# A change to a kernel

A Trainium2 kernel in Tile. Each change is traced through the code before it is run; then its result is given, and at the end why.

## The inputs

From the reference program:

~~~python
D_MODEL = 1024
BATCH = 1
SEQ = 512
DEPTH = 2
N_MIXERS = 4
EPS = 1e-6
Q_BLOCK = 128
D_FF = 4 * D_MODEL
DSA_HEADS = 8
DSA_HEAD_DIM = D_MODEL // DSA_HEADS
IDX_HEADS = 8
IDX_DIM = 64
TOPK_MAX = 256
DSA_IN = 3 * D_MODEL + IDX_HEADS * IDX_DIM + IDX_DIM + IDX_HEADS
CONV_WIDTH = 31
MLA_HEADS = 16
MLA_Q_LORA = 384
MLA_KV_LORA = 256
MLA_NOPE = 64
MLA_ROPE = 32
MLA_V = 64
ROPE_THETA = 10000.0
MLA_IN = MLA_Q_LORA + MLA_KV_LORA + MLA_ROPE
GDN_HEADS = 8
GDN_DK = 128
GDN_DV = 128
GDN_CONV = 4
GDN_CHUNK = 64
GDN_HK = GDN_HEADS * GDN_DK
GDN_HV = GDN_HEADS * GDN_DV
GDN_IN = 2 * GDN_HK + 2 * GDN_HV + 2 * GDN_HEADS
_first_inputs = first_inputs
_narrow_inputs = first_inputs
N_EVEN = (DEPTH + 1) // 2
N_ODD = DEPTH // 2
NORM_EPS = 1e-6
RG_WIDTH = D_MODEL
RG_HEADS = 8
RG_HEAD_DIM = RG_WIDTH // RG_HEADS
RG_CONV = 4
RG_C = 8.0
RG_CONV_LEFT = 2
SC_WIDTH = D_MODEL
SC_CONV = 3
SC_CONV_LEFT = 1
EVEN_IN = 2 * RG_WIDTH + 4 * SC_WIDTH
EVEN_MIX = RG_WIDTH + SC_WIDTH
def setup_inputs(seed=0):
    out = dict(first_inputs(seed))
    for name, value in second_inputs(seed + 1).items():
        if name != "x":
            out[name + "_2"] = value
    return out
def setup_inputs(seed=0):
    import zlib
    import numpy as np
    out = dict(_drawn_inputs(seed))
    spreads = {}
    factors = {'even_norm_post_2': 2.693,
     'rg_conv_b_2': 8.0,
     'rg_gate_b_2': 8.0,
     'odd_norm_post_2': 3.616,
     'gla_norm_g_2': 3.165}
    for name, (base, spread) in spreads.items():
        noise = np.random.default_rng([zlib.crc32(name.encode()), seed]).standard_normal(out[name].shape)
        drawn = base * np.exp(spread * noise) if base else spread * noise
        out[name] = __import__('jax').numpy.asarray(drawn.astype(out[name].dtype))
    for name, factor in factors.items():
        out[name] = (out[name] * factor).astype(out[name].dtype)
    return out
~~~

## The kernel

This version passes the check below. Parts that the changes do not touch are left out, as marked.

~~~python
from contextlib import ExitStack
import concourse.bass as bass
import concourse.tile as tile
from concourse import mybir
from concourse._compat import with_exitstack
F32 = mybir.dt.float32
F32R = mybir.dt.float32r
U32 = mybir.dt.uint32
AF = mybir.ActivationFunctionType
ALU = mybir.AluOpType
PSUM = bass.MemoryType.PSUM
P = 128
NT = 512
KD = 8
# ... lines 15 to 38 left out
def tile_model(ctx, tc, xT, wall, gwall, vecs, wglr, wdw, dft, out, taps=None):
# ... lines 40 to 44 left out
    const = ctx.enter_context(tc.tile_pool(name="const", bufs=1))
    stage = ctx.enter_context(tc.tile_pool(name="stage", bufs=1))
    ring = ctx.enter_context(tc.tile_pool(name="ring", bufs=1))
    big = ctx.enter_context(tc.tile_pool(name="big", bufs=1))
    ps = ctx.enter_context(tc.tile_pool(name="ps", bufs=1, space=PSUM))
    R = 3
    PAIRS = 2
    RGH, XAB, DCH, HDH, TKH = 0.7, 6, 1.0, 2.0, 1.5
    def psum(tag, name):
        n = {"mm": 3, "a": 2, "b": 2, "c": 1}[tag]
        return ps.tile([P, NT], F32, tag=tag, name=name, bufs=n)
    st = {"split": 0, "dma": 0, "lo": dve, "own": None, "credit": 0.0, "rot": 0}
# ... lines 57 to 60 left out
            t = stage.tile([P, 2048], F32, tag="stg", name="stg", bufs=PAIRS)
# ... lines 62 to 68 left out
    def split_to(i):
        while st["split"] <= min(i, 2 * NPAIR - 1):
# ... lines 71 to 77 left out
            eng = st["lo"]
# ... lines 79 to 89 left out
    bg = []
    def step(n=1.0):
        if n == "all":
            for g in list(bg):
                try:
                    next(g)
                except StopIteration:
                    bg.remove(g)
            return
        st["credit"] += n
        while st["credit"] >= 1.0 and bg:
            st["credit"] -= 1.0
            g = bg.pop(0)
            try:
                next(g)
                bg.insert(st["rot"] if len(bg) >= st["rot"] else len(bg), g)
            except StopIteration:
                st["credit"] += 1.0
        if not bg:
            st["credit"] = 0.0
    def drain():
        while bg:
            step()
    def mac(o, hi, lo, k, w, xh, xl, first, last, ns=slice(0, NT)):
        pe.matmul(o, lhsT=hi[:, w], rhs=xh[:, k, ns], start=first, stop=False)
        pe.matmul(o, lhsT=hi[:, w], rhs=xl[:, k, ns], start=False, stop=False)
        pe.matmul(o, lhsT=lo[:, w], rhs=xh[:, k, ns], start=False, stop=last)
    def chunk(o, xh, xl, hook=0, wt=None, ks=range(KD)):
        hi, lo = wt or weights()
        for k in ks:
            mac(o, hi, lo, k, slice(k * P, (k + 1) * P), xh, xl, k == 0, k == KD - 1)
            if k % 2 and hook:
# ... lines 122 to 136 stand in the diff
            else:
                last.append((k, hi, lo))
        for n in range(8):
            for k, hi, lo in last:
                mac(outs[n], hi, lo, k, slice(n * P, (n + 1) * P), xh, xl, False, k == KD - 1)
    vec = const.tile([P, NVEC], F32, name="vec")
    nc.sync.dma_start(vec, vecs)
    def V(name, i=0, n=1):
        o = VEC[name] + i
        return vec[:, o:o + n]
    warm = const.tile([P, 1], F32, name="warm")
    dve.memset(warm, 0.0)
    act.activation(warm, warm, AF.Copy)
    h = big.tile([P, KD, NT], F32, name="h")
    XH = big.tile([P, KD, NT], F32R, name="XH")
    XL = big.tile([P, KD, NT], F32R, name="XL")
# ... lines 153 to 157 left out
    ident = const.tile([P, P], F32, name="ident")
    dve.memset(ident, 1.0)
    pool.affine_select(ident, ident, pattern=[[-1, P]], compare_op=ALU.is_equal, fill=0.0, base=0, channel_multiplier=1)
    onesc = const.tile([P, 1], F32, name="onesc")
    dve.memset(onesc, 1.0 / 1024)
# ... lines 163 to 165 left out
    rs = const.tile([P, NT], F32, name="rs")
    rs2 = const.tile([P, NT], F32, name="rs2")
    sacc = const.tile([P, NT], F32, name="sacc")
    sacc2 = const.tile([P, NT], F32, name="sacc2")
    tmp_pool = [None]
    def tmp(name="t"):
        return tmp_pool[0].tile([P, NT], F32, tag="t", name=name, bufs=tmp_pool[1])
    def operand(k, g):
        act.activation(XH[:, k, :], h[:, k, :], AF.Copy, scale=g)
        dve.scalar_tensor_tensor(XL[:, k, :], h[:, k, :], g, XH[:, k, :].bitcast(F32), op0=ALU.mult, op1=ALU.subtract)
    def add_sq(k, src, acc, scale=1.0):
        if k == 0:
            act.activation(acc, src, AF.Square, scale=scale)
        else:
            t = tmp("sq")
            act.activation(t, src, AF.Square, scale=scale)
            pool.tensor_tensor(out=acc, in0=acc, in1=t, op=ALU.add)
    def prime(func):
        act.activation(warm, warm, func)
    def means(m, acc, col, scale_col):
        for j in range(4):
            for a, src in enumerate(acc):
                pe.matmul(m[:, col + j:col + j + 1], lhsT=src[:, j * P:(j + 1) * P], rhs=scale_col, start=a == 0, stop=a == len(acc) - 1)
    def spread(dst, cols):
        b = psum("c", "spread")
        for j in range(4):
            pe.matmul(b[:, j * P:(j + 1) * P], lhsT=cols[:, j:j + 1].to_broadcast([P, P]), rhs=ident, start=True, stop=True)
        act.activation(dst, b, AF.Copy)
    def small(name):
        return const.tile([P, 4], F32, tag="small", name=name, bufs=6)
    def rsqrt_cols(dst, src):
        s = small("sd")
        n = src.shape[-1]
# ... lines 199 to 211 stand in the diff
    def split(dh, dl, src):
        act.activation(dh, src, AF.Copy)
        dve.tensor_tensor(out=dl, in0=src, in1=dh, op=ALU.subtract)
    def tap(name, src):
        if name in taps:
            nc.sync.dma_start(taps[name], src)
    with ExitStack() as d1:
        dp = d1.enter_context(tc.tile_pool(name="dsa", bufs=1))
        tmp_pool[:] = [dp, 5]
        kT = dp.tile([P, 8, NT], F32, name="kT")
        vS = dp.tile([P, 4, 1024], F32, name="vS")
# ... lines 223 to 230 left out
        for k in range(KD):
            operand(k, V("gmix", k))
            if k == 1:
                split_to(0)
        for k in range(KD):
            add_sq(k, h[:, k, :], sacc)
# ... lines 237 to 243 left out
        first = [psum("mm", "kiwi")]
        chunk(first[0], XH, XL)
        for m in range(4):
            first.append(psum("mm" if m < 2 else "a", "qi"))
# ... lines 248 to 254 stand in the diff
        def prep():
            yield
            act.activation(rT, rc, AF.Copy)
            pt = psum("a", "wiT")
            for j in range(4):
                pe.transpose(pt[:, j * P:(j + 1) * P], kw[:, j * P:(j + 1) * P], ident)
            act.activation(wiT, pt.rearrange("p (j c) -> p j c", j=4)[:, :, 64:72], AF.Copy, scale=8 ** -0.5 * 64 ** -0.5)
# ... lines 262 to 265 left out
            d = tmp("kid")
            dve.tensor_tensor(out=d[0:64], in0=kw[0:64], in1=mu[0:64], op=ALU.subtract)
            sq = tmp("kisq")
# ... lines 269 to 273 left out
            sd = tmp("kisd")
            act.activation(sd[0:64], va[0:64], AF.Sqrt, bias=eps[0:64])
            ri = tmp("kiri")
            dve.reciprocal(ri[0:64], sd[0:64])
            dve.tensor_tensor(out=d[0:64], in0=d[0:64], in1=ri[0:64], op=ALU.mult)
            dve.tensor_scalar(kiT[0:64], d[0:64], V("ikg")[0:64], V("ikb")[0:64], op0=ALU.mult, op1=ALU.add)
# ... lines 280 to 309 left out
        bg.extend(index(j) for j in range(1, 4))
# ... lines 311 to 314 left out
        for g in range(2):
            acc = [psum("mm", "v0"), psum("mm", "v1"), psum("a", "v2"), psum("a", "v3")]
# ... lines 317 to 330 left out
        drain()
# ... lines 332 to 337 left out
        def attend():
            units = [(hd, j) for hd in range(8) for j in range(4)]
            live = {}
            onow = {}
            def logits(u):
                hd, j = u
# ... lines 344 to 354 left out
                ri = ap.tile([P, 1], F32, tag="ri", name="ri", bufs=4)
# ... lines 356 to 359 left out
            def transp(u):
                hd, j = u
# ... lines 362 to 368 left out
            def pv(u):
                hd, j = u
# ... lines 371 to 391 left out
        for m in range(8):
            o = psum("mm", "q")
            chunk(o, XH, XL, hook=2 if m else 0)
            q = dp.tile([P, NT], F32, tag="q", name="q", bufs=3)
            dve.tensor_tensor(out=q, in0=o, in1=rs, op=ALU.mult)
            qh[m] = q
            if m == 0:
                bg.append(attend())
        part = []
        for i in range(3):
            o = psum("mm", "wo")
            wt = weights(2 - i)
            chunk(o, OH, OL, hook=2, wt=wt, ks=range(KD - 2))
            part.append((o, wt))
        for o, wt in part:
            chunk(o, OH, OL, hook=0, wt=wt, ks=range(KD - 2, KD - 1))
        drain()
        for m in range(8):
            if m < 3:
                o, wt = part[m]
                chunk(o, OH, OL, wt=wt, ks=range(KD - 1, KD))
                split_to(cur[0] + m)
            else:
                o = psum("mm", "wo")
                chunk(o, OH, OL)
# ... lines 417 to 423 stand in the diff
            UH = mp.tile([P, KD, NT], F32R, name="UH")
            UL = mp.tile([P, KD, NT], F32R, name="UL")
            acc = mp.tile([P, KD, NT], F32, name="acc")
            for g in range(4):
                for m in range(8):
# ... lines 429 to 435 stand in the diff
                    u = tmp("u")
                    dve.tensor_tensor(out=u, in0=r, in1=r, op=ALU.mult)
                    act.activation(UH[:, m, :], u, AF.Copy)
                    pool.tensor_tensor(out=UL[:, m, :], in0=u, in1=UH[:, m, :], op=ALU.subtract)
                for m in range(8):
                    o = psum("mm", "w2")
                    chunk(o, UH, UL)
                    a = acc[:, m, :]
                    if g == 0:
                        act.activation(a, o, AF.Copy)
                    elif g < 3:
                        dve.tensor_tensor(out=a, in0=o, in1=a, op=ALU.add)
                    else:
                        t = tmp("y")
# ... lines 450 to 457 stand in the diff
        tmp_pool[:] = [cp, 6]
        YH = cp.tile([P, KD, NT], F32R, name="YH")
        YL = cp.tile([P, KD, NT], F32R, name="YL")
        y = cp.tile([P, KD, NT], F32, name="y")
# ... lines 462 to 469 left out
        sS = cp.tile([P, NT], F32, name="sS")
        E1 = cp.tile([P, NT], F32, name="E1")
        dsum = cp.tile([P, NT], F32, name="dsum")
# ... lines 473 to 486 stand in the diff
            eng = dve if last else pool
            if m == 0:
                act.activation(dsum, ym, AF.Copy)
                act.activation(sacc, ym, AF.Square)
            else:
                eng.tensor_tensor(out=dsum, in0=dsum, in1=ym, op=ALU.add)
                t = tmp("sq")
                act.activation(t, ym, AF.Square)
                eng.tensor_tensor(out=sacc, in0=sacc, in1=t, op=ALU.add)
        def conv(m, u):
            yield
            t = psum("b", "uT")
            for b in range(4):
                pe.transpose(t[:, b * P:(b + 1) * P], u[:, b * P:(b + 1) * P], ident)
            uT = cp.tile([P, NT], F32, tag="uT", name="uT", bufs=1)
            act.activation(uT, t, AF.Copy)
# ... lines 503 to 510 left out
            for i in range(2):
                for j in range(2):
                    q = cp.tile([NF, NT], F32, tag="pq", name="pq", bufs=6)
                    w = Wf[j][:, m * P:(m + 1) * P][:, None, :].to_broadcast([NF, 4, P])
# ... lines 515 to 517 left out
            dve.tensor_tensor(out=pr[0, 1], in0=pr[0, 1], in1=pr[1, 0], op=ALU.add)
# ... lines 519 to 523 left out
            for b in range(4):
                bb = slice(b * P, (b + 1) * P)
                pe.matmul(o[:, bb], lhsT=pr[0, 0][:, bb], rhs=inv[0], start=True, stop=False)
                pe.matmul(o[:, bb], lhsT=pr[0, 1][:, bb], rhs=inv[1], start=False, stop=True)
            act.activation(y[:, m, :], o, AF.Identity, bias=V("bdw", m))
            yield
            if m < 4:
                if m == 1:
                    pool.tensor_tensor(out=sS, in0=y[:, 0, :], in1=y[:, 1, :], op=ALU.add)
                elif m > 1:
                    pool.tensor_tensor(out=sS, in0=sS, in1=y[:, m, :], op=ALU.add)
                if m == 3:
# ... lines 536 to 539 left out
                    act.activation(sS, c, AF.Copy)
                    for q in range(4):
                        centre(q)
                        yield
            else:
# ... lines 545 to 568 stand in the diff
        means(c1, [dsum], 0, onesc)
        means(c1, [sacc], 4, onesc)
        e1, v = small("e1"), small("v")
        act.activation(e1, c1[:, 0:4], AF.Copy)
        dve.tensor_tensor(out=v, in0=e1, in1=e1, op=ALU.mult)
        dve.tensor_tensor(out=v, in0=c1[:, 4:8], in1=v, op=ALU.subtract)
        rsqrt_cols(rc, v)
        prime(AF.Sigmoid)
        dve.tensor_tensor(out=e1, in0=e1, in1=rc, op=ALU.mult)
# ... lines 578 to 594 stand in the diff
        for m in range(8):
            add_sq(m, h[:, m, :], sacc)
    tap("h3", h)
    gfe = const.tile([P, 8], F32, name="gfe")
    dve.tensor_tensor(out=gfe, in0=V("gfin", 0, 8), in1=V("epre", 0, 8), op=ALU.mult)
    def after_last(m):
# ... lines 601 to 607 stand in the diff
        tmp_pool[:] = [ep, 6]
        sz = ep.tile([P, KD, NT], F32, name="sz")
        yb = ep.tile([P, KD, NT], F32, name="yb")
# ... lines 611 to 614 left out
        gp = e2.enter_context(tc.tile_pool(name="rg", bufs=1))
        def softplus_neg():
            lam = V("rlam", 0, 16)
            al = gp.tile([P, 16], F32, name="al")
            act.activation(al, lam, AF.Abs)
            ex = gp.tile([P, 16], F32, name="ex")
            act.activation(ex, al, AF.Exp, scale=-1.0)
            de = gp.tile([P, 16], F32, name="de")
            dve.tensor_scalar(de, ex, 2.0, None, op0=ALU.add)
            dve.reciprocal(de, de)
            s = gp.tile([P, 16], F32, name="s1")
            dve.tensor_tensor(out=s, in0=ex, in1=de, op=ALU.mult)
            s2 = gp.tile([P, 16], F32, name="s2")
            dve.tensor_tensor(out=s2, in0=s, in1=s, op=ALU.mult)
            pl = gp.tile([P, 16], F32, name="pl")
            dve.memset(pl, 1.0 / 19)
            for n in (17, 15, 13, 11, 9, 7, 5, 3, 1):
                dve.tensor_tensor(out=pl, in0=pl, in1=s2, op=ALU.mult)
                dve.tensor_scalar(pl, pl, 1.0 / n, None, op0=ALU.add)
            dve.tensor_tensor(out=pl, in0=pl, in1=s, op=ALU.mult)
            mn = gp.tile([P, 16], F32, name="mn")
            dve.tensor_scalar(mn, lam, -1.0, 0.0, op0=ALU.mult, op1=ALU.max)
# ... lines 637 to 643 stand in the diff
            rsqrt_cols(rc, m[:, 0:4])
            t, r2 = small("t"), small("r2")
            dve.tensor_tensor(out=t, in0=rc, in1=rc, op=ALU.mult)
# ... lines 647 to 653 stand in the diff
        def gate_split():
            t = gw.pop("st")
            wh = gp.tile([P, 1024], F32R, tag="gwh", name="gwh", bufs=1)
            wl = gp.tile([P, 1024], F32R, tag="gwl", name="gwl", bufs=1)
            act.activation(wh, t, AF.Copy)
            pool.tensor_tensor(out=wl, in0=t, in1=wh, op=ALU.subtract)
            gw["w"] = (wh, wl)
        def gate_load(g):
            t = gp.tile([P, 1024], F32, tag="gst", name="gst", bufs=1)
            nc.sync.dma_start(t, gwall[g])
            gw["st"] = t
        def rg(m):
            while m not in xas:
                yield
            xa = xas.pop(m)
            u = gp.tile([P, NT], F32, tag="ua", name="ua", bufs=2)
            w0 = VEC["rcw"] + m * 4
            dve.tensor_scalar(u, xa[:, 0:NT], vec[:, w0:w0 + 1], V("rcb", m), op0=ALU.mult, op1=ALU.add)
            for k in range(1, 4):
                dve.scalar_tensor_tensor(u, xa[:, k:k + NT], vec[:, w0 + k:w0 + k + 1], u, op0=ALU.mult, op1=ALU.add)
            yield
# ... lines 675 to 680 stand in the diff
            wh, wl = gw["w"]
            for d in range(2):
                for g in range(2):
                    q = (m % 2) * 4 + d * 2 + g
                    w = slice(q * P, (q + 1) * P)
# ... lines 686 to 689 left out
                    s = gp.tile([P, NT], F32, tag="ri", name="ri", bufs=5)
                    act.activation(s, o, AF.Sigmoid, bias=V("rgb", m * 4 + d * 2 + g))
# ... lines 692 to 697 left out
            while m not in zas:
                yield
            sg = tmp("sg")
            act.activation(sg, sz[:, m, :], AF.Sigmoid)
            pool.tensor_tensor(out=sz[:, m, :], in0=sz[:, m, :], in1=sg, op=ALU.mult)
            th, aa, hs = [], [], []
            for d in range(2):
                t = gp.tile([P, NT], F32, tag="th", name="th", bufs=2)
                act.activation(t, si[d, 0], AF.Tanh, scale=cx[:, 2 * m + d:2 * m + d + 1])
                th.append(t)
                pool.tensor_tensor(out=si[d, 1], in0=si[d, 1], in1=u, op=ALU.mult)
            yield
            for d in range(2):
                a = gp.tile([P, NT], F32, tag="aa", name="aa", bufs=2)
                act.activation(a, si[d, 0], AF.Exp, scale=ncx[:, 2 * m + d:2 * m + d + 1])
                act.activation(si[d, 0], a, AF.Square)
                dve.scalar_tensor_tensor(th[d], si[d, 0], 1.0, th[d], op0=ALU.add, op1=ALU.mult)
                aa.append(a)
            yield
            for d in range(2):
                act.activation(th[d], th[d], AF.Sqrt)
                dve.tensor_tensor(out=th[d], in0=si[d, 1], in1=th[d], op=ALU.mult)
                hh = gp.tile([P, NT], F32, tag="hh", name="hh", bufs=2)
                if d == 0:
                    dve.tensor_tensor_scan(hh, aa[d], th[d], 0.0, op0=ALU.mult, op1=ALU.add)
                else:
                    dve.tensor_tensor_scan(hh[:, ::-1], aa[d][:, ::-1], th[d][:, ::-1], 0.0, op0=ALU.mult, op1=ALU.add)
                hs.append(hh)
                yield
            pool.tensor_tensor(out=hs[0], in0=hs[0], in1=hs[1], op=ALU.add)
            pool.tensor_tensor(out=sz[:, m, :], in0=sz[:, m, :], in1=hs[0], op=ALU.mult)
            yield
        gate_load(0)
# ... lines 731 to 746 stand in the diff
            pool.memset(xa[:, 0:2], 0.0)
            pool.memset(xa[:, NT + 2:], 0.0)
            dve.tensor_tensor(out=xa[:, 2:NT + 2], in0=o, in1=rs2, op=ALU.mult)
            xas[m] = xa
            bg.append(rg(m))
        def do_za(m):
            o = psum("mm", "za")
            chunk(o, XH, XL, hook=RGH)
            dve.tensor_tensor(out=sz[:, m, :], in0=o, in1=rs2, op=ALU.mult)
            zas.add(m)
        for kind, m in XZ:
            (do_xa if kind == "x" else do_za)(m)
        for m in range(8):
            o = psum("mm", "gc")
            chunk(o, XH, XL, hook=RGH)
            gcs = tmp("gc")
            act.activation(gcs, o, AF.Copy)
            o = psum("mm", "xb")
            chunk(o, XH, XL, hook=RGH)
            pr = tmp("gx")
# ... lines 767 to 780 left out
            o = psum("mm", "zb")
            chunk(o, XH, XL, hook=RGH)
            z = tmp("zb")
            dve.tensor_tensor(out=z, in0=o, in1=rs2, op=ALU.mult)
            sg = tmp("sg")
            act.activation(sg, z, AF.Sigmoid)
            dve.tensor_tensor(out=cv, in0=cv, in1=z, op=ALU.mult)
            dve.tensor_tensor(out=cv, in0=cv, in1=sg, op=ALU.mult)
            dve.scalar_tensor_tensor(h[:, m, :], h[:, m, :], V("gfin", m), rs, op0=ALU.mult, op1=ALU.mult)
        drain()
# ... lines 791 to 796 left out
        for k in range(KD):
            split(XH[:, k, :], XL[:, k, :], yb[:, k, :])
        acc = yb
        for m in range(8):
            o = psum("mm", "wob")
            chunk(o, XH, XL)
            act.activation(acc[:, m, :], o, AF.Copy)
            split(BH[:, m, :], BL[:, m, :], sz[:, m, :])
        for m in range(8):
            o = psum("mm", "woa")
# ... lines 807 to 820 stand in the diff
        tmp_pool[:] = [op, 6]
        e2 = ExitStack()
        gp = e2.enter_context(tc.tile_pool(name="gla", bufs=1))
# ... lines 824 to 835 stand in the diff
        Sm = []
        for d in range(2):
            mf = gp.tile([P, P], F32, name=f"mf{d}")
# ... lines 839 to 841 left out
            mk.append(mf.bitcast(U32)[:, None, :].to_broadcast([P, 4, P]))
            t = gp.tile([P, 4, P], F32, name=f"Sm{d}")
            pool.memset(t, 0.0)
# ... lines 845 to 861 stand in the diff
        qs = 128 ** -0.5
        def decay(hd):
            la, ex, C = {}, {}, {}
            for d in range(2):
                z = psum("b", "z")
                r0 = 32 * d
                pe.matmul(z, lhsT=wgl[r0:r0 + 16, hd * P:(hd + 1) * P], rhs=lrT[r0:r0 + 16, :], start=True, stop=True)
                b = V("bgl", d * 4 + hd)
                az = tmp("az")
                act.activation(az, z, AF.Abs, bias=b)
                act.activation(az, az, AF.Exp, scale=-1.0)
                t = tmp("la")
                dve.tensor_scalar(t, z, b, 0.0, op0=ALU.add, op1=ALU.min)
                la[d], ex[d] = t, az
                yield
            for d in range(2):
# ... lines 878 to 880 left out
                if d == 0:
                    dve.tensor_tensor_scan(c, rst, la[d], 0.0, op0=ALU.mult, op1=ALU.add)
                else:
                    dve.tensor_tensor_scan(c[:, ::-1], rst, la[d][:, ::-1], 0.0, op0=ALU.mult, op1=ALU.add)
# ... lines 885 to 888 left out
                gm = gp.tile([P, 4], F32, name=f"gm{hd}{d}")
                dve.tensor_tensor(out=gm, in0=tot[:, :, 0], in1=mid[:, :, 0], op=ALU.subtract)
                if d == 0:
                    dve.tensor_tensor(out=gm[:, 0:3], in0=gm[:, 0:3], in1=mid[:, 1:4, 0], op=ALU.add)
                else:
                    dve.tensor_tensor(out=gm[:, 1:4], in0=gm[:, 1:4], in1=mid[:, 0:3, 0], op=ALU.add)
                gam[hd, d] = gm
                M = la[d]
                dve.tensor_tensor(out=M.rearrange("p (a b) -> p a b", a=4), in0=C4, in1=mid.to_broadcast([P, 4, P]), op=ALU.subtract)
            for d in (1, 0):
                dst = qkb if d else qk
                act.activation(gam[hd, d], gam[hd, d], AF.Exp, scale=GA)
                act.activation(ex[d], la[d], AF.Exp, scale=GA)
                act.activation(la[d], la[d], AF.Exp, scale=-GA)
                dve.scalar_tensor_tensor(dst[:, hd, :], qk[:, hd, :], qs, ex[d], op0=ALU.mult, op1=ALU.mult)
                pool.tensor_tensor(out=dst[:, 4 + hd, :], in0=qk[:, 4 + hd, :], in1=la[d], op=ALU.mult)
# ... lines 905 to 910 stand in the diff
                s = psum("b", "gsc")
                for p in range(4):
# ... lines 913 to 947 stand in the diff
                o = psum("a", "go")
                ec = slice(hd * 256 + eh * P, hd * 256 + (eh + 1) * P)
                eu = slice(eh * P, (eh + 1) * P)
                for p in range(4):
                    pp = slice(p * P, (p + 1) * P)
                    pe.matmul(o[:, pp], lhsT=vS[:, p, ec], rhs=Sc[:, p, :], start=True, stop=False)
                    if p > 0:
                        pe.matmul(o[:, pp], lhsT=U[0, p][:, eu], rhs=E[hd, 0][0][:, pp], start=False, stop=p == 3)
                    if p < 3:
                        pe.matmul(o[:, pp], lhsT=U[1, p][:, eu], rhs=E[hd, 1][0][:, pp], start=False, stop=True)
                t = tmp("osq")
# ... lines 959 to 964 stand in the diff
            rh = small("rh")
            rsqrt_cols(rh, m[:, 0:4])
            yield
            ri = tmp("ori")
# ... lines 969 to 986 stand in the diff
                for kk in range(2):
                    k = 2 * c + kk
                    wh = hi[:, kk * 512:(kk + 1) * 512]
                    wl = lo[:, kk * 512:(kk + 1) * 512]
                    for t in range(4):
                        xs = slice(t * P, (t + 1) * P)
# ... lines 993 to 1003 stand in the diff
            z = tmp("rz")
            dve.tensor_tensor(out=z, in0=o, in1=rs, op=ALU.mult)
            sg = gp.tile([P, NT], F32, tag="sr", name="sr", bufs=8)
            act.activation(sg, z, AF.Sigmoid)
            pool.tensor_tensor(out=sg, in0=z, in1=sg, op=ALU.mult)
            sr[m] = sg
        def tosplit():
            for m in range(8):
                while m not in done:
                    yield
                split(XH[:, m, :], XL[:, m, :], sr[m])
        ts = tosplit()
        while bg:
            step()
            next(ts, None)
        for _ in ts:
            pass
        e2.close()
        yp = e.enter_context(tc.tile_pool(name="yout", bufs=1))
        st["own"] = (yp, 8)
# ... lines 1024 to 1029 stand in the diff
                if half == 0:
                    wts.append(weights())
                hi, lo = wts[m]
# ... lines 1033 to 1059 stand in the diff
    f = np.arange(NF)
    ang = lambda j: 2.0 * np.pi * ((np.asarray(j)[:, None] * f[None, :]) % n) / n
    t = np.zeros((P, NDFT), np.float64)
    own = ang(np.arange(P) + TAPS - 1)
    t[:, 0:NF], t[:, NF:2 * NF] = np.cos(own), -np.sin(own)
    before = ang(np.arange(TAPS - 1))
# ... lines 1066 to 1071 left out
def _layout(a):
# ... lines 1073 to 1075 left out
    def cols(w, c0, c1):
        for c in range(c0, c1, P):
            chunks.append(w[:, c:c + P].reshape(KD, P, P).transpose(1, 0, 2).reshape(P, 1024))
    def rows(w, c0, c1):
        for c in range(c0, c1, 512):
            for k in range(0, KD, 2):
                chunks.append(w[k * P:(k + 2) * P, c:c + 512].reshape(2, P, 512).transpose(1, 0, 2).reshape(P, 1024))
    def mlp(i):
        w1, w2 = f("mlp_w1")[i], f("mlp_w2")[i]
        for g in range(4):
            cols(w1, g * 1024, (g + 1) * 1024)
            cols(w2[g * 1024:(g + 1) * 1024], 0, 1024)
# ... lines 1088 to 1115 left out
    lr = w[:, 3072:3104]
# ... lines 1117 to 1177 left out
~~~

## The check

Each version is built for the chip and then run in the instruction-level simulator with its race detector on. The run must end, and the outputs must be finite and agree with the reference within bounds. A version can fail by a data race, a semaphore race, a deadlock, NaN or inf, wrong values, a read of memory that it has not written, or a refusal by the build. The simulator fills memory that was never written with NaN and refuses most reads of bytes that still belong to an earlier tile. Tile gives a tile its slot at its first write; tiles of one tag take their slots in the order in which the code first writes them, while other ready work may be reordered; a deadlock over slots is found when the kernel is built.

## Change 1, to the kernel above

~~~diff
--- before.py
+++ after.py
@@ -122,15 +122,22 @@
                 step(hook)
     def banks8():
         return [psum(t, "ko") for t in ("mm", "mm", "mm", "a", "a", "b", "b", "c")]
-    def kouter(outs, xh, xl, each=None):
-        if each:
-            each(0)
-            each(1)
+    def kouter(outs, xh, xl, each=()):
+        n_st = len(each)
+        def feed(i):
+            for s in reversed(range(n_st)):
+                m = i - s
+                if 0 <= m < KD:
+                    each[s](m)
+        fed = 0
+        for i in range(n_st + 1):
+            feed(fed)
+            fed += 1
         last = []
         for k in range(KD):
             hi, lo = weights()
-            if each and k + 2 < KD:
-                each(k + 2)
+            feed(fed)
+            fed += 1
             if k < KD - 2:
                 for n in range(8):
                     mac(outs[n], hi, lo, k, slice(n * P, (n + 1) * P), xh, xl, k == 0, False)
@@ -199,13 +206,10 @@
         act.activation(s[:, :n], src, AF.Sqrt, bias=eps)
         dve.reciprocal(dst, s[:, :n])
     rc = const.tile([P, 4], F32, name="rc")
-    def finish_rstd(acc, dst, between=None):
+    def stats(acc):
         m = psum("c", "mean")
         means(m, [acc], 0, onesc)
         rsqrt_cols(rc, m[:, 0:4])
-        if between:
-            between()
-        spread(dst, rc)
     def new_h(k, g):
         operand(k, g)
         add_sq(k, h[:, k, :], sacc)
@@ -248,7 +252,9 @@
             chunk(first[-1], XH, XL)
             if m == 1:
                 st["lo"] = pool
-                finish_rstd(sacc, rs)
+                stats(sacc)
+            if m == 2:
+                spread(rs, rc)
         dve.tensor_tensor(out=kw, in0=first[0], in1=rs, op=ALU.mult)
         for m in range(4):
             dve.tensor_tensor(out=qi[:, m, :], in0=first[1 + m], in1=rs, op=ALU.mult)
@@ -417,7 +423,7 @@
             dve.tensor_tensor(out=h[:, m, :], in0=o, in1=h[:, m, :], op=ALU.add)
             new_h(m, V("gmlp", m))
     tap("h1", h)
-    def mlp(nextg, after):
+    def mlp(after):
         with ExitStack() as e:
             mp = e.enter_context(tc.tile_pool(name="mlp", bufs=1))
             tmp_pool[:] = [mp, 8]
@@ -429,7 +435,9 @@
                     o = psum("mm", "w1")
                     chunk(o, XH, XL)
                     if g == 0 and m == 4:
-                        finish_rstd(sacc, rs)
+                        stats(sacc)
+                    if g == 0 and m == 5:
+                        spread(rs, rc)
                         dve.tensor_tensor(out=rs2, in0=rs, in1=rs, op=ALU.mult)
                     r = tmp("relu")
                     act.activation(r, o, AF.Relu)
@@ -450,8 +458,10 @@
                         dve.tensor_tensor(out=t, in0=o, in1=a, op=ALU.add)
                         dve.tensor_tensor(out=t, in0=t, in1=rs2, op=ALU.mult)
                         dve.tensor_tensor(out=h[:, m, :], in0=h[:, m, :], in1=t, op=ALU.add)
-                        after(m)
-    mlp(None, lambda m: new_h(m, V("gmix", 8 + m)))
+                        if m:
+                            after(m - 1)
+            after(7)
+    mlp(lambda m: new_h(m, V("gmix", 8 + m)))
     tap("h2", h)
     with ExitStack() as e:
         cp = e.enter_context(tc.tile_pool(name="conv", bufs=1))
@@ -473,14 +483,12 @@
         ones512 = cp.tile([P, P], F32, name="ones512")
         pool.memset(ones512, 1.0 / 512)
         def wfreq():
-            for _ in range(5):
-                yield
             for i in range(2):
                 for c in range(2):
                     o = psum("b", "wf")
                     pe.matmul(o[0:NF], lhsT=fw[i], rhs=wn[:, c * 512:(c + 1) * 512], start=True, stop=True)
                     act.activation(Wf[i][:, c * 512:(c + 1) * 512], o[0:NF], AF.Copy)
-                    yield
+                yield
         def centre(m, last=False):
             ym = y[:, m, :]
             dve.tensor_tensor(out=ym, in0=ym, in1=sS, op=ALU.subtract)
@@ -545,24 +553,35 @@
                 centre(m, m == 7)
             yield
         bg.append(wfreq())
-        for m in range(8):
-            o = psum("mm", "a2")
-            chunk(o, XH, XL, hook="all")
-            if m == 0:
-                finish_rstd(sacc, rs)
+        wait = []
+        def gate_half(m, o):
             t2 = tmp("t2")
             dve.tensor_tensor(out=t2, in0=o, in1=rs, op=ALU.mult)
             sg = tmp("sg")
             act.activation(sg, t2, AF.Sigmoid, bias=V("bpw1", 8 + m))
             if m == 7:
                 prime(AF.Sqrt)
-            o = psum("mm", "a1")
-            chunk(o, XH, XL, hook="all")
+            sgs[m] = sg
+        def lin_half(m, o):
             t1 = tmp("t1")
             dve.tensor_tensor(out=t1, in0=o, in1=rs, op=ALU.mult)
             u = cp.tile([P, NT], F32, tag="u", name="u", bufs=2)
-            dve.scalar_tensor_tensor(u, t1, V("bpw1", m), sg, op0=ALU.add, op1=ALU.mult)
+            dve.scalar_tensor_tensor(u, t1, V("bpw1", m), sgs.pop(m), op0=ALU.add, op1=ALU.mult)
             bg.append(conv(m, u))
+        sgs = {}
+        for c in range(16):
+            m = c // 2
+            o = psum("mm", "a1" if c % 2 else "a2")
+            chunk(o, XH, XL, hook="all" if c > 2 else 0)
+            if c == 1:
+                stats(sacc)
+            if c == 2:
+                spread(rs, rc)
+            wait.append((lin_half if c % 2 else gate_half, m, o))
+            if c >= 2:
+                while wait:
+                    f, mm, oo = wait.pop(0)
+                    f(mm, oo)
         while bg:
             step("all")
         c1 = psum("b", "lnm")
@@ -578,17 +597,23 @@
         spread(rs, rc)
         spread(E1, e1)
         outs = banks8()
-        def lnorm(m):
+        zz = {}
+        def ln_a(m):
             ym = y[:, m, :]
             dve.tensor_tensor(out=ym, in0=ym, in1=rs, op=ALU.mult)
             dve.tensor_tensor(out=ym, in0=ym, in1=E1, op=ALU.subtract)
+        def ln_b(m):
+            ym = y[:, m, :]
             z = tmp("z")
             sg = tmp("sg")
             act.activation(sg, ym, AF.Sigmoid, scale=V("lng", m), bias=V("lnb", m))
             act.activation(z, ym, AF.Identity, scale=V("lng", m), bias=V("lnb", m))
+            zz[m] = (z, sg)
+        def ln_c(m):
+            z, sg = zz.pop(m)
             dve.tensor_tensor(out=z, in0=z, in1=sg, op=ALU.mult)
             split(YH[:, m, :], YL[:, m, :], z)
-        kouter(outs, YH, YL, each=lnorm)
+        kouter(outs, YH, YL, [ln_a, ln_b, ln_c])
         for m in range(8):
             dve.scalar_tensor_tensor(h[:, m, :], outs[m], V("bpw2", m), h[:, m, :], op0=ALU.add, op1=ALU.add)
             operand(m, V("gmlp", 8 + m))
@@ -601,7 +626,7 @@
         operand(m, gfe[:, m:m + 1])
         add_sq(m, h[:, m, :], sacc)
         add_sq(m, h[:, m, :], sacc2, scale=V("gfin", m))
-    mlp(None, after_last)
+    mlp(after_last)
     tap("h4", h)
     with ExitStack() as e:
         ep = e.enter_context(tc.tile_pool(name="even", bufs=1))
@@ -637,7 +662,7 @@
             dve.scalar_tensor_tensor(cx, pl, 2.0, mn, op0=ALU.mult, op1=ALU.add)
             dve.tensor_scalar(cx, cx, 8.0, None, op0=ALU.mult)
             dve.tensor_scalar(ncx, cx, -1.0, None, op0=ALU.mult)
-        def comb_scale():
+        def comb_a():
             m = psum("c", "mean")
             means(m, [sacc], 0, onesc)
             means(m, [sacc2], 4, onesc)
@@ -647,7 +672,10 @@
             dve.tensor_tensor(out=t, in0=m[:, 4:8], in1=t, op=ALU.mult)
             rsqrt_cols(r2, t)
             dve.tensor_tensor(out=r2, in0=r2, in1=rc, op=ALU.mult)
-            spread(rs2, r2)
+            comb["r2"] = r2
+        comb = {}
+        def comb_b():
+            spread(rs2, comb["r2"])
             spread(rs, rc)
             pool.tensor_tensor(out=rq, in0=rs2, in1=rs2, op=ALU.mult)
         xas, zas, gw = {}, set(), {}
@@ -675,6 +703,7 @@
             uh = gp.tile([P, NT], F32R, tag="uah", name="uah", bufs=2)
             ul = gp.tile([P, NT], F32R, tag="ual", name="ual", bufs=2)
             split(uh, ul, u)
+            yield
             yield
             yield
             si = {}
@@ -731,16 +760,18 @@
         def do_xa(m):
             o = psum("mm", "xa")
             chunk(o, XH, XL, hook=RGH)
+            xaw.append((m, o))
             if m == 0:
-                xaw.append(o)
-                return
-            if m == 1:
-                comb_scale()
                 softplus_neg()
-                put_xa(0, xaw[0])
                 gate_split()
                 gate_load(1)
-            put_xa(m, o)
+            if m == 1:
+                comb_a()
+            if m >= 2:
+                if m == 2:
+                    comb_b()
+                while xaw:
+                    put_xa(*xaw.pop(0))
         xaw = []
         def put_xa(m, o):
             xa = gp.tile([P, NT + 3], F32, tag="xa", name="xa", bufs=XAB)
@@ -807,14 +838,18 @@
             chunk(o, BH, BL)
             dve.tensor_tensor(out=acc[:, m, :], in0=o, in1=acc[:, m, :], op=ALU.add)
             add_sq(m, acc[:, m, :], sacc)
-        finish_rstd(sacc, rs)
+            if m == 6:
+                prime(AF.Sqrt)
+        stats(sacc)
+        spread(rs, rc)
         def next_x(m):
             t = tmp("yn")
             dve.scalar_tensor_tensor(t, acc[:, m, :], V("epost", m), rs, op0=ALU.mult, op1=ALU.mult)
             dve.tensor_tensor(out=h[:, m, :], in0=h[:, m, :], in1=t, op=ALU.add)
+        def next_op(m):
             new_h(m, V("opre", m))
         oqk = banks8()
-        kouter(oqk, XH, XL, each=next_x)
+        kouter(oqk, XH, XL, [next_x, next_op])
     tap("h5", h)
     with ExitStack() as e:
         op = e.enter_context(tc.tile_pool(name="odd", bufs=1))
@@ -824,12 +859,12 @@
         vS = gp.tile([P, 4, 1024], F32, name="vS2")
         qk = gp.tile([P, 8, NT], F32, name="qk")
         qkb = gp.tile([P, 8, NT], F32, name="qkb")
-        lrT = gp.tile([P, NT], F32, name="lrT")
+        lrT = sacc2
         rT = gp.tile([P, 4], F32, name="rT2")
         wgl = gp.tile([48, NT], F32, name="wgl")
         nc.sync.dma_start(wgl[0:16], wglr[0])
         nc.sync.dma_start(wgl[32:48], wglr[1])
-        rst = gp.tile([P, NT], F32, name="rst")
+        rst = rs2
         pool.memset(rst, 1.0)
         pool.memset(rst.rearrange("p (a b) -> p a b", a=4)[:, :, 0:1], 0.0)
         mk = []
@@ -845,17 +880,22 @@
             Sm.append(t)
         ones256 = gp.tile([P, 1], F32, name="ones256")
         pool.memset(ones256, 1.0 / 256)
-        for m in (0, 1, 7):
-            act.activation(qk[:, m, :], oqk[m], AF.Copy)
-        o = psum("mm", "lr")
-        chunk(o, XH, XL)
-        finish_rstd(sacc, rs)
+        for m in range(8):
+            if m % 2:
+                dve.tensor_copy(qk[:, m, :], oqk[m])
+            else:
+                act.activation(qk[:, m, :], oqk[m], AF.Copy)
+        lro = psum("mm", "lr")
+        chunk(lro, XH, XL)
+        stats(sacc)
         act.activation(rT, rc, AF.Copy)
-        dve.tensor_tensor(out=lrT, in0=o, in1=rs, op=ALU.mult)
-        for m in range(2, 7):
-            dve.tensor_tensor(out=qk[:, m, :], in0=oqk[m], in1=rs, op=ALU.mult)
-        for m in (0, 1, 7):
-            pool.tensor_tensor(out=qk[:, m, :], in0=qk[:, m, :], in1=rs, op=ALU.mult)
+        def scale_qk():
+            spread(rs, rc)
+            dve.tensor_tensor(out=lrT, in0=lro, in1=rs, op=ALU.mult)
+            for m in (0, 4, 1, 5, 2, 6, 3, 7):
+                pool.tensor_tensor(out=qk[:, m, :], in0=qk[:, m, :], in1=rs, op=ALU.mult)
+            yield
+            yield
         GA = 1.0 / 16
         E = {}
         gam = {}
@@ -905,6 +945,9 @@
                 E[hd, d] = (dst[:, hd, :], dst[:, 4 + hd, :])
                 yield
         def head(hd):
+            while len(live) == 2:
+                yield
+            live.append(hd)
             U = {}
             for d in range(2):
                 qt, kt = E[hd, d]
@@ -913,35 +956,52 @@
                     pp = slice(p * P, (p + 1) * P)
                     pe.matmul(s[:, pp], lhsT=kt[:, pp], rhs=qt[:, pp], start=True, stop=True)
                 dve.copy_predicated(Sm[d], mk[d], s.rearrange("p (a b) -> p a b", a=4))
-                if d == 1:
-                    Sc = gp.tile([P, 4, P], F32, tag="Sc", name="Sc", bufs=1)
-                    pool.tensor_tensor(out=Sc, in0=Sm[0], in1=Sm[1], op=ALU.add)
-                yield
+            Sc = gp.tile([P, 4, P], F32, tag="Sc", name="Sc", bufs=2)
+            pool.tensor_tensor(out=Sc, in0=Sm[0], in1=Sm[1], op=ALU.add)
+            yield
+            while kb:
+                yield
+            kb.append(hd)
+            order = [list(range(3)), list(range(3, 0, -1))]
+            kts = []
+            for d in range(2):
+                kt = E[hd, d][1]
                 t = psum("b", "ktT")
-                order = range(3) if d == 0 else range(3, 0, -1)
-                for p in order:
+                for p in order[d]:
                     pp = slice(p * P, (p + 1) * P)
                     pe.transpose(t[:, pp], kt[:, pp], ident)
-                kT_ = gp.tile([P, NT], F32, tag="kTs", name="kTs", bufs=2)
+                k_ = gp.tile([P, NT], F32, tag="kTs", name="kTs", bufs=3)
                 sl = slice(0, 3 * P) if d == 0 else slice(P, 4 * P)
-                act.activation(kT_[:, sl], t[:, sl], AF.Copy)
-                yield
-                Z = None
-                gm = gam[hd, d]
-                for p in order:
-                    kp = psum("b", "kv")
-                    pe.matmul(kp[:, :256], lhsT=kT_[:, p * P:(p + 1) * P], rhs=vS[:, p, hd * 256:(hd + 1) * 256], start=True, stop=True)
+                act.activation(k_[:, sl], t[:, sl], AF.Copy)
+                kts.append(k_)
+            yield
+            yield
+            Z = [None, None]
+            for i in range(3):
+                kp = psum("b", "kv")
+                for d in range(2):
+                    p = order[d][i]
+                    pe.matmul(kp[:, d * 256:(d + 1) * 256], lhsT=kts[d][:, p * P:(p + 1) * P], rhs=vS[:, p, hd * 256:(hd + 1) * 256], start=True, stop=True)
+                for d in range(2):
+                    p = order[d][i]
+                    gm = gam[hd, d]
+                    kd = kp[:, d * 256:(d + 1) * 256]
                     zt = gp.tile([P, 256], F32, tag="Z", name="Z", bufs=4)
-                    if Z is None:
-                        dve.tensor_copy(zt, kp[:, :256])
+                    if i == 0:
+                        dve.tensor_copy(zt, kd)
                     else:
-                        pprev = p - 1 if d == 0 else p + 1
-                        dve.scalar_tensor_tensor(zt, Z, gm[:, pprev:pprev + 1], kp[:, :256], op0=ALU.mult, op1=ALU.add)
-                    Z = zt
+                        q = order[d][i - 1]
+                        dve.scalar_tensor_tensor(zt, Z[d], gm[:, q:q + 1], kd, op0=ALU.mult, op1=ALU.add)
+                    Z[d] = zt
                     ut = gp.tile([P, 256], F32, tag="U", name="U", bufs=12)
                     act.activation(ut, zt, AF.Copy, scale=gm[:, p:p + 1])
                     U[d, p + 1 if d == 0 else p - 1] = ut
-                    yield
+                if i == 2:
+                    kb.clear()
+                yield
+            while not vdone or busy:
+                yield
+            busy.append(hd)
             os_ = []
             sq = []
             for eh in range(2):
@@ -959,6 +1019,8 @@
                 act.activation(t, o, AF.Square)
                 sq.append(t)
                 os_.append(o)
+                if eh:
+                    live.remove(hd)
                 yield
             m = psum("c", "om")
             means(m, sq, 0, ones256)
@@ -969,18 +1031,31 @@
             spread(ri, rh)
             yield
             for eh in range(2):
-                on = tmp("on")
-                dve.scalar_tensor_tensor(on, os_[eh], V("glg", eh), ri, op0=ALU.mult, op1=ALU.mult)
                 m = 2 * hd + eh
                 while m not in sr:
                     yield
+                on = tmp("on")
+                dve.scalar_tensor_tensor(on, os_[eh], V("glg", eh), ri, op0=ALU.mult, op1=ALU.mult)
+                if eh:
+                    busy.clear()
                 pool.tensor_tensor(out=sr[m], in0=on, in1=sr[m], op=ALU.mult)
                 done.append(m)
                 yield
         done = []
+        vdone = []
+        busy = []
+        kb = []
+        live = []
         sr = {}
+        bg.append(scale_qk())
         bg.extend(decay(i) for i in range(4))
         for g in range(2):
+            if g == 1:
+                while len(bg) > 2:
+                    step()
+                bg.insert(0, head(0))
+                bg.insert(2, head(1))
+                st["rot"] = 2
             acc = [psum("mm", "v0"), psum("mm", "v1"), psum("a", "v2"), psum("a", "v3")]
             for c in range(4):
                 hi, lo = weights()
@@ -993,11 +1068,12 @@
                         pe.matmul(acc[t], lhsT=XH[:, k, xs], rhs=wh, start=k == 0, stop=False)
                         pe.matmul(acc[t], lhsT=XH[:, k, xs], rhs=wl, start=False, stop=False)
                         pe.matmul(acc[t], lhsT=XL[:, k, xs], rhs=wh, start=False, stop=k == KD - 1)
-                    step(DCH)
+                    step(DCH if g == 0 else 2 * DCH)
             for t in range(4):
                 act.activation(vS[:, t, g * 512:(g + 1) * 512], acc[t], AF.Copy, scale=rT[:, t:t + 1])
-        drain()
-        bg.extend(head(hd) for hd in range(4))
+        vdone.append(1)
+        bg.extend([head(2), head(3)])
+        st["rot"] = 1
         for m in range(8):
             o = psum("mm", "r")
             chunk(o, XH, XL, hook=HDH)
@@ -1024,6 +1100,24 @@
         acc = yp.tile([P, KD, NT], F32, name="yacc")
         wts = []
         HN = NT // 2
+        def tail_a(half):
+            mt = psum("c", "mean")
+            for j in range(2):
+                t0 = half * HN + j * P
+                pe.matmul(mt[:, j:j + 1], lhsT=sacc[:, t0:t0 + P], rhs=onesc, start=True, stop=True)
+            rsqrt_cols(rc[:, 2 * half:2 * half + 2], mt[:, 0:2])
+        def tail_b(half):
+            hs = slice(half * HN, (half + 1) * HN)
+            b = psum("c", "spread")
+            for j in range(2):
+                pe.matmul(b[:, j * P:(j + 1) * P], lhsT=rc[:, 2 * half + j:2 * half + j + 1].to_broadcast([P, P]), rhs=ident, start=True, stop=True)
+            act.activation(rs[:, hs], b[:, :HN], AF.Copy)
+            for m in range(8):
+                eng = pool if m in (2, 5) else dve
+                eng.tensor_tensor(out=acc[:, m, hs], in0=acc[:, m, hs], in1=rs[:, hs], op=ALU.mult)
+                eng.tensor_tensor(out=h[:, m, hs], in0=h[:, m, hs], in1=acc[:, m, hs], op=ALU.add)
+                if m % 2:
+                    nc.sync.dma_start(out[:, m - 1:m + 1, hs], h[:, m - 1:m + 1, hs])
         for half in range(2):
             hs = slice(half * HN, (half + 1) * HN)
             for m in range(8):
@@ -1033,27 +1127,19 @@
                 o = psum("mm", "wod")
                 for k in range(KD):
                     mac(o[:, :HN], hi, lo, k, slice(k * P, (k + 1) * P), XH, XL, k == 0, k == KD - 1, hs)
-                act.activation(acc[:, m, hs], o[:, :HN], AF.Copy, scale=V("opost", m))
+                if half and m == 2:
+                    tail_a(0)
+                if half and m == 3:
+                    tail_b(0)
                 if m == 0:
                     act.activation(sacc[:, hs], o[:, :HN], AF.Square)
                 else:
                     t = tmp("sq")
                     act.activation(t[:, :HN], o[:, :HN], AF.Square)
-                    pool.tensor_tensor(out=sacc[:, hs], in0=sacc[:, hs], in1=t[:, :HN], op=ALU.add)
-            mt = psum("c", "mean")
-            for j in range(2):
-                pe.matmul(mt[:, j:j + 1], lhsT=sacc[:, half * HN + j * P:half * HN + (j + 1) * P], rhs=onesc, start=True, stop=True)
-            rsqrt_cols(rc[:, 0:2], mt[:, 0:2])
-            b = psum("c", "spread")
-            for j in range(2):
-                pe.matmul(b[:, j * P:(j + 1) * P], lhsT=rc[:, j:j + 1].to_broadcast([P, P]), rhs=ident, start=True, stop=True)
-            act.activation(rs[:, hs], b[:, :HN], AF.Copy)
-            for m in range(8):
-                eng = pool if m in (3, 6) else dve
-                eng.tensor_tensor(out=acc[:, m, hs], in0=acc[:, m, hs], in1=rs[:, hs], op=ALU.mult)
-                eng.tensor_tensor(out=h[:, m, hs], in0=h[:, m, hs], in1=acc[:, m, hs], op=ALU.add)
-                if m % 2:
-                    nc.sync.dma_start(out[:, m - 1:m + 1, hs], h[:, m - 1:m + 1, hs])
+                    (dve if m == 7 else pool).tensor_tensor(out=sacc[:, hs], in0=sacc[:, hs], in1=t[:, :HN], op=ALU.add)
+                act.activation(acc[:, m, hs], o[:, :HN], AF.Copy, scale=V("opost", m))
+        tail_a(1)
+        tail_b(1)
 def _dft():
     import numpy as np
     n = 2 * (NF - 1)
~~~

### Trace

1. Hunks in order.
- `kouter`: `each` becomes a list of stages with a `feed` counter.
- `finish_rstd` becomes `stats` (bank `c`, `rc`), with `spread` issued separately; the call sites in dsa and `mlp` move apart.
- `mlp`: `after` lags one block.
- conv: `wfreq` starts at once; the gate and linear halves are queued in `wait`.
- `lnorm` is cut in three.
- even: `comb_a`/`comb_b`, one more yield in `rg`, `xaw` drained at m=2.
- odd: `lrT = sacc2`, `rst = rs2`, `scale_qk`; heads are interleaved through `live`, `kb`, `busy`, `vdone`; `Sc` 2 slots, `kTs` 3, `kv` packs both directions in one bank.
- output: `tail_a`, `tail_b`, with half 0's tail inside half 1.

2. `kouter`, three stages. The prologue feeds i=0..3, so stage 2 has done m=0 and 1. Trip k feeds i=4+k, so stage 2 does m=k+2 before `mac` k. At k=5 stage 2 does 7; at k=6 and 7 `0 <= m < KD` rejects all. With two stages the prologue is i=0..2 and trip k gives stage 1 m=k+2. Every operand slice is written before its matmul. `ln_b` holds two temporaries per m, and the reversed order runs `ln_c(m-2)` before `ln_b(m-1)`: at most four of six slots.

3. dsa: `first` takes mm×3 and a×2. `stats` and `spread` use `c` one after the other, and `rs` is written at m=2, ahead of `kw`'s multiply.

4. `mlp`: `spread` and the `rs2` line both sit under g=0, m=5; `rs2` is first read at g=3. `after(m-1)` runs for 0..6 and `after(7)` inside the `with`, while `tmp` is still open. XH is rewritten after its last `w1` read, and w2 reads UH/UL.

5. conv: c=0,1,2 hold the three mm banks. At c=2, `spread` comes first and the queue then drains gate 0, lin 0, gate 1, so c=3's bank has a printed releaser. Could conv(0) read `Wf` too early? bg is [wfreq, conv0]. In round 1 wfreq writes Wf[0] and conv0 meets its opening yield; in round 2 wfreq, first in the list, writes Wf[1] before conv0 goes on. `sgs[m]` is set before each pop. conv1 now trails conv0 by four rounds rather than eight. It remains behind it in the list, so `y[:, 0, :]` is written before the `sS` add. The `pq` tag has six slots; conv0's release needs only its own matmuls, not a later `pq`.

6. even: `softplus_neg` uses its own tiles. `gate_split` follows `gate_load(0)`, and `gate_load(1)` follows the split. `comb["r2"]` is one of six `small` slots: sd, t, r2, sd make four. Three `xa` banks are held until m=2, exactly mm's three. Could `do_za` read `rs2` before `comb_b`? That depends on whether `XZ` begins with three x entries; `XZ` is not printed, so the point stays open and is not guessed at.

7. `next_x` then `next_op`: h[m] is updated one feed before `new_h` reads it. `new_h(0)` restarts `sacc` after `stats` has read it.

8. odd setup: `sacc2` was last read in `comb_a`, and `rs2` in the even loop. Neither name is printed again in the odd part, and both are const tiles, so ordinary dependencies order the reuse. All eight `oqk` banks are copied raw, then `scale_qk` multiplies by `rs`. `rc` is untouched between `stats` and the deferred `spread`, since heads write `rh`. `lro` with v0 and v1 makes mm three, and the first step releases it. GpSimd touches only `qk` and `rs`, both SBUF. Space: +2 KiB `Sc`, +2 KiB `kTs`, −2 KiB `lrT`, −2 KiB `rst`: zero.

9. Head scheduling. `while len(bg) > 2` leaves decay2 and decay3, so E for heads 0 and 1 exists (with `rot` 0; two decays interleaved would hold eight of six temporaries). The list becomes [head0, decay2, head1, decay3] and rot=2 rotates three. Heads 0 and 1 read vS columns 0..511, written at the end of g=0. The `go` matmuls need bank tag `a`, held by v2/v3, and `while not vdone or busy` keeps them after those copies.

10. Can head2 read E[2, d] before it exists? head2 is appended behind decay2 and decay3, and rot=1 alternates only the first two entries. head2 reaches the front two with at most one entry ahead. decay2 leads decay3, so that entry is never decay2 unless decay3 had finished first, which the order forbids. head3 likewise enters after the short decay3 ends.

11. Slots per head: U is 6 and `live` admits two heads, giving 12 of 12; `live.remove` follows the last U read. `Sc` is 2 of 2. Z: i=0 and i=1 fill four, and i=2 reuses those whose readers are already issued. `kTs` holds two under `kb`. `a` holds two under `busy`, cleared after the second `on` has read its bank.

12. Temporaries, six slots. A paused decay3 may hold four (la, ex twice), and head1 adds two `osq`. Then `rz` waits for an `osq`, whose release is `means`, needing no temporary, so other ready work can run. Later 4 + `ori` leaves one slot for `rz` or `on`; `on` needs sr, and sr needs only `rz`, issued before it. A decay's scan tile c is released by vector work alone as far as printed. No cycle is found.

13. `kv`: d=0 fills columns 0..255 with start=True, then d=1 columns 256..511 with start=True. By the Trainium skill's PSUM page, `first_mm` clears bits over the bank but not data; both groups are single closed matmuls, so d=0's result survives. U keys: d=0 gives 1..3, d=1 gives 2,1,0, matching the `go` reads.

14. Python-level waits: `kb` clears at i=2 unconditionally. `busy` needs sr, and all eight are set before `while bg`. `live` empties behind `busy`. No endless loop.

15. Output: `tail_a(0)` reads sacc columns 0..255, complete after half 0's m=7 add. `rc` halves are disjoint, as are `rs`, acc and h halves. `tail_b(0)` and `tail_b(1)` together store all of `out`. The vector add on `sacc` at m=7 replaces a pool add on the same tile, with tracked dependencies.

16. Weighing: no printed line yields a certain fault. The riskiest new access is head0 and head1 sharing the U and temporary slots with decay3; `while len(live) == 2` and `while not vdone or busy` close it. The remaining doubts are `XZ` against `comb_b` (stale `rs2`, wrong values) and the unprinted decay lines (a slot deadlock). The forecast is a pass.

Verdict before the run: it passes the check (chance of passing: 80 in 100).

### Result

The version passed the check.

## Why change 1 passed

A near version deadlocked:

~~~text
DeadlockException: Deadlock detected!
Tile stg_12090 (needed by I-12091, InstDMACopy from kernel.py::66) is waiting for a slot of tag 'stg' (without tag= or offset=, a tile's tag is its name) of pool 'stage' (bufs=2); all of that tag's slots are held by stg_11764, stg_11956.
Tile rz_12023 (needed by I-12024, InstTensorTensor from kernel.py::1081) is waiting for a slot of tag 't' of pool 'odd' (bufs=6); all of that tag's slots are held by az_12005, az_12018, la_12008, la_12021, on_11995, ori_11988.
Tile ktT_12123 (needed by I-12124, InstMatmult from kernel.py::972) is waiting for a slot of tag 'b' of pool 'ps' (bufs=2); all of that tag's slots are held by gsc_12103, gsc_12109.
[cut]
~~~

From that version to this one:

~~~diff
--- before.py
+++ after.py
@@ -1032,11 +1032,11 @@
             yield
             for eh in range(2):
+                m = 2 * hd + eh
+                while m not in sr:
+                    yield
                 on = tmp("on")
                 dve.scalar_tensor_tensor(on, os_[eh], V("glg", eh), ri, op0=ALU.mult, op1=ALU.mult)
                 if eh:
                     busy.clear()
-                m = 2 * hd + eh
-                while m not in sr:
-                    yield
                 pool.tensor_tensor(out=sr[m], in0=on, in1=sr[m], op=ALU.mult)
                 done.append(m)
~~~

The tightest place is the normalisation loop at the end of `head`, because heads now share the six slots of tag `t` with unfinished decays. The line that keeps it right is `while m not in sr`, placed before `on = tmp("on")`.

The near version wrote `on` first and then yielded until `sr[m]` existed. Its message shows the six slots held by two `az`, two `la`, `on` and `ori`, with `rz` waiting. `on` is freed by `pool.tensor_tensor(out=sr[m], in0=on, in1=sr[m], op=ALU.mult)`. That `sr[m]` is made from `z = tmp("rz")`, so `on` and `rz` wait on each other. The `az` and `la` tiles belong to a decay in mid-course. Their later steps likely sit behind `rz` in code order, but part of those lines is left out. The waits of `stg` and `ktT` are likely consequences.

With the wait first, `rz` is written before `on`. The same holders then number five, so `rz` gets the sixth slot, and its multiply frees it for `on`. The slot rule used here comes from the message and the stated slot rule: a slot is taken at first write, in code order within a tag; by itself it does not show why the decay's later steps stay behind `rz`.

The kernel before the change also wrote `on` before the wait. There `drain()` finished every decay before the heads were added, so those four slots were not held.

On a chip. No chip run of this version is shown, and a pass in the simulator leaves that open.

The trace in hindsight. The forecast was right. Step 12 decided it: "4 + `ori` leaves one slot for `rz` or `on`", with `rz` "issued before it". The near message confirms that count, with `on` as the sixth holder.

Step 16 is false where it says `while len(live) == 2` and `while not vdone or busy` "close it". Both lines also stand in the near version, which deadlocked. For the temporaries the closing line is `while m not in sr` ahead of `on`.

Step 10 asserts without a count that head3 enters after decay3 ends. Step 6 left `XZ` open, and step 12 rested partly on unprinted decay lines. The pass settles both doubts for the simulator and the build.

To carry over. When a change interleaves generators that share one slot tag, check at each yield which slots stay held. A tile that stays held across a wait whose fulfilment needs a new slot of the same tag must not be written before that wait, unless a slot is sure to remain or come free, as one did remain in the kernel before the change.
